# A change to a kernel

A Trainium2 kernel in raw Bass. Each change is traced through the code before it is run; then its result is given, and at the end why.

## The inputs

From the reference program:

~~~python
D_MODEL = 1024
BATCH = 1
SEQ = 512
DEPTH = 2
DEC_BATCH = 8
DEC_SEQ = 4
PAST_LEN = 4096
PAGE_SIZE = 128
N_MIXERS = 2
N_RET_LAYERS = (DEPTH + 1) // 2
N_DN_LAYERS = DEPTH // 2
RET_HEADS = 4
RET_DK = D_MODEL // RET_HEADS
RET_DV = 2 * RET_DK
RET_QW = RET_HEADS * RET_DK
RET_VW = RET_HEADS * RET_DV
RET_IN = 2 * RET_QW + 2 * RET_VW
RET_CHUNK = 128
DN_QK_HEADS = 8
DN_V_HEADS = 16
DN_DK = 128
DN_DV = 128
DN_QW = DN_QK_HEADS * DN_DK
DN_VW = DN_V_HEADS * DN_DV
DN_CONV_CH = 2 * DN_QW + DN_VW
DN_IN = DN_CONV_CH + DN_VW + 2 * DN_V_HEADS
DN_CONV_W = 4
DN_CHUNK = 64
N_EXPERTS = 16
N_GROUPS = 4
EXPERTS_PER_GROUP = N_EXPERTS // N_GROUPS
TOP_K = 2
GROUP_SCORE_K = 2
D_EXPERT = D_MODEL // 4
N_MOD = 6
ALPHA = (2.0 * DEPTH) ** 0.25
BETA_INIT = (8.0 * DEPTH) ** -0.25
LN_EPS = 1e-5
F32 = jnp.float32
kernel_name = "hybrid_retention_gdn_groupmoe_step"
~~~

The reference program's inputs, by name, type and shape:

~~~text
x_prompt: float32 [1, 512, 1024]
x_sample: float32 [8, 4, 1024]
state_ret: float32 [1, 8, 4, 256, 512]
state_dn: float32 [1, 8, 16, 128, 128]
state_conv: float32 [1, 8, 3, 4096]
c_prompt: float32 [1, 1024]
c_sample: float32 [8, 1024]
w_ada: float32 [2, 1024, 6144]
b_ada: float32 [2, 6144]
ln_g: float32 [2, 2, 1024]
ln_b: float32 [2, 2, 1024]
ret_w_in: float32 [1, 1024, 6144]
ret_gn_g: float32 [1, 512]
ret_w_out: float32 [1, 2048, 1024]
dn_w_in: float32 [1, 1024, 6176]
dn_conv_w: float32 [1, 4, 4096]
dn_a_log: float32 [1, 16]
dn_dt_bias: float32 [1, 16]
dn_norm_g: float32 [1, 128]
dn_w_out: float32 [1, 2048, 1024]
router_w: float32 [1024, 16]
router_b: float32 [16]
moe_w_gu: float32 [2, 16, 1024, 512]
moe_w_down: float32 [2, 16, 256, 1024]
~~~

## The kernel

This version passes the check below. Parts that the changes do not touch are left out, as marked.

~~~python
from contextlib import ExitStack
import numpy as np
import concourse.bass as bass
from concourse import mybir
F32 = mybir.dt.float32
I32 = mybir.dt.int32
U32 = mybir.dt.uint32
ALU = mybir.AluOpType
ACT = mybir.ActivationFunctionType
AX = mybir.AxisListType
P = 128
D = 1024
KD = D // P
SEQ, DECB, DECL = 512, 8, 4
NPT = SEQ // P
NS = DECB * DECL
NTOK = SEQ + NS
NT = NPT + 1
NMOD = 6
MODW = NMOD * D
W = 512
HEADS = 4
DK, DV = 256, 512
NE = 16
DE = 256
RING = 3
ALPHA = float((2.0 * 2) ** 0.25)
LN_EPS = 1e-5
# ... lines 29 to 34 stand in the diff
    return slice(P * t, P * t + rows(t))
class Chain:
    def __init__(self, eng, sem):
        self.eng, self.sem, self.n = eng, sem, 0
    def mark(self, ins):
        self.n += 1
        ins.then_inc(self.sem, 1)
        return self.n
# ... lines 43 to 45 left out
class Core:
    def __init__(self, nc, ctx, dram):
        self.nc, self.ctx, self.dram = nc, ctx, dram
# ... lines 49 to 53 left out
        self.ps = [ctx.enter_context(nc.psum_tensor(f"bank{i}", [P, W], F32)) for i in range(8)]
# ... lines 55 to 80 left out
    def sb(self, ctx, name, shape, dt=F32):
        return ctx.enter_context(self.nc.sbuf_tensor(name, shape, dt))
# ... lines 83 to 94 left out
    def bias_in(self, sp, n, to=None):
        l, col = n // (MODW // W), W * (n % (MODW // W))
        if to is None:
            if n > 4:
                sp.wait_ge(self.ada_out, 16 * (n - 4))
            to = self.res[:]
        src = self.dram["b_ada"][l, col:col + W].rearrange("(j o c) -> j o c", j=4, o=1).broadcast_to([4, NS, P])
        sp.dma_start(to, src).then_inc(self.ada_bias, 16)
    def modulation_out(self, sp, n, src=None):
# ... lines 104 to 106 left out
        to = self.dram["mod"][:, l * MODW + col:l * MODW + col + W].rearrange("r (j c) -> j r c", j=4)
# ... lines 108 to 116 left out
    def keep_modulation(self, dve, n, bank, to=None, last=None):
        to = self.res[:] if to is None else to
# ... lines 119 to 121 left out
class Stage:
    def __init__(self, core, name):
        self.core, self.name, self.sems, self.ctx = core, name, [], ExitStack()
    def __enter__(self):
        return self
    def sem(self, name):
        s = self.core.nc.alloc_semaphore(f"{self.name}_{name}")
        self.sems.append(s)
        return s
    def pool_sem(self, name):
        return self.core.nc.alloc_semaphore(f"{self.name}_{name}")
    def sb(self, name, shape, dt=F32):
        return self.core.sb(self.ctx, f"{self.name}_{name}", shape, dt)
# ... lines 135 to 146 left out
def setup_and_features(core):
    nc, d, ps = core.nc, core.dram, core.ps
    with Stage(core, "ada") as st:
# ... lines 150 to 159 left out
        def kept(eng, k):
            eng.wait_ge(s[("act_kept", "dve_kept")[k % 2]], k // 2 + 1)
        with nc.Block() as block:
# ... lines 163 to 217 left out
            def _(act):
# ... lines 219 to 227 left out
                act.activation(modT[:, 2:4, :], ps[6][:, 2 * P:4 * P].rearrange("p (n f) -> p n f", n=2), ACT.Identity,
                               bias=1.0).then_inc(s["modT_kept"], 1)
# ... lines 230 to 255 left out
        last = pe.matmul(bank[NS * j:NS * (j + 1), :], core.hT[:, k, SEQ:NTOK], core.ring[:, w % RING, k, :],
                         start=(k < 4), stop=(k >= 4), skip_group_check=True)
    return last
def turn_tile(pe, core, src, t, banks):
    n = rows(t)
    for k in range(KD):
        last = pe.transpose(core.ps[banks[k // 4]][:, (k % 4) * n:(k % 4 + 1) * n],
                            src[0:n, k * P:(k + 1) * P], core.ident[0:n, 0:n])
    return last
def keep_turned(act, core, t, banks, done, dst=None):
    n = rows(t)
    for half in range(2):
        to = core.hT[:, 4 * half:4 * half + 4, tok(t)] if dst is None else dst[:, 4 * half:4 * half + 4, 0:n]
        act.activation(to, core.ps[banks[half]][:, 0:4 * n].rearrange("p (k n) -> p k n", k=4),
                       ACT.Copy).then_inc(done, 1)
def retention(core):
    nc, d = core.nc, core.dram
    ps = core.ps
    H = HEADS
    UNITS = 3 * NT
    with Stage(core, "ret") as st:
        qk = st.sb("qk", [P, NT, W])
        turned = st.sb("turned", [P, 4, P])
# ... lines 279 to 299 left out
        oT = core.oT
# ... lines 301 to 326 left out
        with nc.Block() as block:
            @block.sync
            def _(sp):
                for to, name in ((cos, "c_cos"), (sin, "c_sin"), (dec, "c_dec"), (qdec, "c_qdec"), (kdec, "c_kdec"),
                                 (sdec, "c_sdec"), (seqmask, "c_seqmask")):
                    sp.dma_start(to[:], d[name]).then_inc(s["consts"], 16)
                sp.dma_start(dec_s[:], d["c_dec_s"]).then_inc(s["consts"], 16)
                sp.dma_start(kdec_s[:], d["c_kdec_s"]).then_inc(s["consts"], 16)
# ... lines 335 to 341 stand in the diff
                        sp.wait_ge(proj, u - 1)
                    for to in empty[share * (u - 2):share * (u - 1)] if u >= 2 else ():
                        sp.dma_start(to, og[:].rearrange("p a n -> p (a n)")).then_inc(s["zeros_out"], 16)
# ... lines 345 to 572 left out
            def _(dve):
                chain = Chain(dve, s["dsteps"])
                dve.wait_ge(s["consts"], 160)
                def project(h, b, t, u):
# ... lines 577 to 584 left out
                    bc = lambda tab: tab[0:n, t, :].unsqueeze(1).broadcast_to([n, 4, P])
# ... lines 586 to 593 left out
                    X = src.rearrange("p (s e) f -> p s e f", e=2)
# ... lines 595 to 604 left out
                def step(what, h, i):
                    n = rows(i)
                    if what == "turn":
# ... lines 608 to 611 left out
                        lo = 0 if i < NPT else P
# ... lines 613 to 661 left out
                    if what == "norm":
                        x, n = o_unit(h, i), rows(i)
                        dve.wait_ge(s["moments"], x + 1)
                        dve.wait_ge(s["gate_done"], x + 1)
# ... lines 666 to 672 stand in the diff
                        dve.wait_ge(s["rstd_done"], x + 1)
                        dve.wait_ge(s["o_done"], x + 1)
# ... lines 675 to 685 left out
def delta_gates(core, t, masks):
    nc, d, ps = core.nc, core.dram, core.ps
    with Stage(core, "gates") as st:
        wab, ab = st.sb("wab", [P, KD, 32]), st.sb("ab", [P, NT, 32])
        dt, al, rowmask = st.sb("dt", [P, 16]), st.sb("al", [P, 16]), st.sb("rowmask", [P, NT])
        x, e = st.sb("x", [P, NT, 16]), st.sb("e", [P, NT, 16])
        gseq = st.sb("gseq", [NS, DECB, 16])
        ones = st.sb("ones", [P, P])
# ... lines 694 to 813 left out
def delta(core, t, masks):
    nc, d, ps = core.nc, core.dram, core.ps
# ... lines 816 to 820 left out
    with Stage(core, "dn") as st:
# ... lines 822 to 829 left out
        T, TT, X = (st.sb(n, [P, 8, NS]) for n in ("T", "TT", "X"))
# ... lines 831 to 880 left out
        def group(g):
            x = NC * g
            out = [("SA", g)] + merge([("SB", g), ("SX", g), ("SP", g), ("S1", g, 0)], a_steps(x) + a_steps(x + 1), conv_steps(g),
                                      at={0: (0.15, 0.4, 0.65, 0.9), 2: (0.0, 0.35, 0.7)})
            out += merge(b_steps(2 * g), a_steps(x + 2) + a_steps(x + 3), s_state(g, 0)[1:],
                         s_state(g, 1) + [("SO", g), ("SN", g), ("SE", g)],
                         at={2: (0.05, 0.12, 0.2), 3: (0.55, 0.65, 0.72, 0.8, 0.86, 0.92, 0.98)})
            out += merge(b_steps(2 * g + 1), c_steps(x) + c_steps(x + 1))
            return out + c_steps(x + 2) + c_steps(x + 3)
        def schedule():
            for g in range(G + 1):
                steps = group(g - 1) if g else []
# ... lines 893 to 922 left out
        with nc.Block() as block:
# ... lines 924 to 1452 left out
            def _(dve):
# ... lines 1454 to 1463 left out
                def convolve(U):
                    g, b, c, half = unit(U)
# ... lines 1466 to 1473 left out
                    for k in range(1, 4):
                        ins = dve.scalar_tensor_tensor(y[:, 0:n], pre[:, F % 2, k:k + n], t.conv[:, ch, k:k + 1], y[:, 0:n],
# ... lines 1476 to 1559 left out
                def solve_step(what, p, l):
# ... lines 1561 to 1588 left out
                    if what == "P" and l == 4:
# ... lines 1590 to 1592 left out
                        for q in range(4):
                            ins = dve.tensor_tensor(TTf[quad(q), b, :, quad(q)], TT[quad(q)], f8(6, quad(q)), ALU.subtract)
# ... lines 1595 to 1607 left out
                def sample_step(what, g, l):
# ... lines 1609 to 1643 left out
                    if what == "S3":
                        hp, half = l
# ... lines 1646 to 1655 left out
                        for k in range(2):
                            for b in range(4 * half, 4 * half + 4):
                                ins = dve.scalar_tensor_tensor(SS[:, k, b, :], SS[:, k, b, :], t.egls[:, b, 2 * n + k:2 * n + k + 1],
# ... lines 1659 to 1675 left out
                def step(what, x, l):
                    chunk_step(what, x)
# ... lines 1678 to 1709 stand in the diff
                        core.bias_in(sp, n, res[:, n - late[0], :])
                    core.load(sp, core.ada_w[late[-1]])
                    sp.wait_ge(core.ada_done, late[-1] + 1)
                sp.wait_ge(planned, 1)
                for v in range(2):
                    e = plan.expert(sp, v)
# ... lines 1716 to 1723 left out
            def _(act):
                act.wait_ge(shifted, 1)
                act.activation(e[:], e[:], ACT.Exp).then_inc(exped, 1)
            @block.tensor
            def _(pe):
                if l == 0:
# ... lines 1730 to 1748 stand in the diff
                dve.tensor_tensor(e[:], logits[:], bc(mx[:], NE), ALU.subtract).then_inc(shifted, 1)
                dve.wait_ge(exped, 1)
                chain(dve.tensor_reduce(mx[:], e[:], AX.X, ALU.add))
                chain(dve.reciprocal(mx[:], mx[:]))
                chain(dve.tensor_tensor(probs[:], e[:], bc(mx[:], NE), ALU.mult))
# ... lines 1754 to 1758 left out
                chain(dve.tensor_reduce(gs[:].rearrange("p t g -> p (t g)"), pairs[:], AX.X, ALU.max))
                def first_best(values, weights, n, out):
                    chain(dve.tensor_reduce(mx[:], values, AX.X, ALU.max))
                    chain(dve.tensor_tensor(out, values, bc(mx[:], n), ALU.is_ge))
# ... lines 1763 to 1769 stand in the diff
                                             sel[:, t, :].rearrange("p (g e) -> p g e", g=4),
# ... lines 1771 to 1781 stand in the diff
                chain(dve.tensor_tensor(mx[:], w[:, 0, :], w[:, 1, :], ALU.add))
                chain(dve.reciprocal(mx[:], mx[:]))
                chain(dve.tensor_tensor(plan.weight[:], w[:], mx[:].unsqueeze(1).broadcast_to([P, 2, NT]), ALU.mult))
# ... lines 1785 to 1833 stand in the diff
            for v in range(2):
                step(v, v, 0, True)
            with eng.Fori(1, last + 1) as p:
                for v in range(2):
                    step(p * 2 + v, v, p, False)
            return last
# ... lines 1840 to 1862 stand in the diff
                    last = pe.transpose(ps[4 + k // 4][:, (k % 4) * P:(k % 4 + 1) * P], x[:, v, k * P:(k + 1) * P],
                                        core.ident[:, :])
                last.then_inc(s["turned"], 1)
            def up(pe, i, v, p, early):
                pe.wait_ge(s["xT_kept"], i * 2 + 2)
                pe.wait_ge(plan.gu_in[v], p * 16 + 16)
                if not early:
                    pe.wait_ge(s["a_done"], i - 1)
# ... lines 1871 to 1891 left out
            def _(pe):
# ... lines 1893 to 1899 left out
                pe.sem_inc(s["y_done"], 1)
                last = tiles(pe, step)
                down(pe, last * 2, 0, last + 1, False)
# ... lines 1903 to 1911 stand in the diff
                    eng.tensor_copy(y[:, v, W:D], ps[3][:, :]).then_inc(s["y_kept_dve"], 1)
            @block.scalar
            def _(act):
                def keep_a(i, v, early):
                    act.wait_ge(s["aT_turned"], i + 1)
                    if not early:
                        act.wait_ge(s["y_done"], i)
                    act.activation(aT[:, v], ps[6][:, 0:2 * P].rearrange("p (k n) -> p k n", k=2), ACT.Copy
                                   ).then_inc(s["aT_kept"], 1)
                def step(i, v, p, early):
                    act.wait_ge(s["turned"], i + 1)
                    if not early:
                        act.wait_ge(s["gu_done"], i - 1)
                    for h in range(2):
# ... lines 1926 to 1932 stand in the diff
                    if not early:
                        act.wait_ge(s["a_done"], i - 1)
# ... lines 1935 to 1969 stand in the diff
    with Stage(core, f"comb{l}") as st:
        ya, yb = st.sb("ya", [P, SLOTS, D]), st.sb("yb", [P, SLOTS, D])
        h = st.sb("h", [P, 2, D]) if more else ya
        r = Residual(core, st, l, 1, more)
        s = {n: st.sem(n) for n in ("steps", "y_used", "weighed", "turned", "kept")}
        for t in range(NT):
            s[f"got{t}"] = st.pool_sem(f"outputs_got{t}")
        late = range(16, 24)
        res = lambda n: core.oT[:, n - late[0], 0:P]
        with nc.Block() as block:
# ... lines 1980 to 1999 left out
            def _(pool):
                r.pchain = Chain(pool, r.psteps)
                def gather(t):
                    n, v = rows(t), t % SLOTS
                    if t >= SLOTS:
                        pool.wait_ge(s["y_used"], t - SLOTS + 1)
                    for j, to in ((0, ya), (1, yb)):
                        pool.indirect_dma_start(out=to[0:n, v, :], out_offset=None, in_=d["y_rows"],
                                                in_offset=bass.IndirectOffsetOnAxis(ap=plan.place[0:n, j, t:t + 1], axis=0)
                                                ).then_inc(s[f"got{t}"], 16)
# ... lines 2010 to 2057 left out
                        turn_tile(pe, core, h[:, t % 2, :], t, (2 * (t % 2), 2 * (t % 2) + 1)).then_inc(s["turned"], 1)
                    modulate(late[7])
            @block.scalar
            def _(act):
# ... lines 2062 to 2068 left out
                for t in range(NT):
                    if t + 2 < NT:
                        weigh(t + 2)
                    if more:
                        act.wait_ge(s["turned"], t + 1)
                        keep_turned(act, core, t, (2 * (t % 2), 2 * (t % 2) + 1), s["kept"])
# ... lines 2075 to 2080 stand in the diff
        self.dn_in = [core.nc.alloc_semaphore(f"experts_dn_in{l}_{v}") for v in range(2)]
        flat = core.ring[:].rearrange("p r k n -> p (r k n)")
        self.wgu = [flat[:, i * KD * W:(i + 1) * KD * W].rearrange("p (k n) -> p k n", k=KD) for i in range(2)]
        self.wdn = [flat[:, 2 * KD * W + i * 2 * D:2 * KD * W + (i + 1) * 2 * D].rearrange("p (k n) -> p k n", k=2)
# ... lines 2085 to 2090 stand in the diff
    def up_weights(self, sp, e, v):
        sp.dma_start(self.wgu[v], self.gu[:, bass.ds(e, 1)].rearrange("p e k f -> p (e k) f")).then_inc(self.gu_in[v], 16)
    def down_weights(self, sp, e, v):
        sp.dma_start(self.wdn[v], self.dn[:, bass.ds(e, 1)].rearrange("p e k f -> p (e k) f")).then_inc(self.dn_in[v], 16)
class Residual:
    def __init__(self, core, st, l, half, more):
        self.core, self.l, self.half, self.more = core, l, half, more
# ... lines 2098 to 2105 left out
        self.x_in = [st.sem(f"x_in{t}") for t in range(NT)]
        self.x_out = st.sem("x_out")
        self.moments, self.rstd_done, self.xn_used, self.x_done, self.h_done, self.psteps = (
            st.sem(n) for n in ("moments", "rstd_done", "xn_used", "x_done", "h_done", "psteps"))
# ... lines 2110 to 2113 left out
        for to, name in ((self.g, "ln_g"), (self.b, "ln_b")):
# ... lines 2115 to 2132 left out
        chain = self.pchain
# ... lines 2134 to 2138 left out
        x, chain = self.x[0:n, t, :], self.pchain
# ... lines 2140 to 2152 left out
    def join(self, dve, chain, t, pieces, y_taken):
# ... lines 2154 to 2160 left out
        for cols, y, scratch in pieces:
            ins = dve.scalar_tensor_tensor(scratch, self.gate[0:n, m, cols], 1.0, y, ALU.add, ALU.mult)
# ... lines 2163 to 2172 left out
    def finish(self, dve, chain, t, h):
        n, v, m = rows(t), t % 2, t // NPT
        x = self.x[0:n, t, :]
        dve.wait_ge(self.moments, t + 1)
        dve.wait_ge(self.rstd_done, t + 1)
        chain(dve.tensor_scalar(x, x, self.mom[0:n, v, 0:1], self.rstd[0:n, v, :], ALU.subtract, ALU.mult))
        if not self.more:
            dve.wait_ge(self.vec_in, self.vec_total)
            dve.tensor_tensor(x, x, self.g[0:n, :], ALU.mult).then_inc(self.xn_used, 1)
            return
# ... lines 2183 to 2197 stand in the diff
        blocks = [core.ring[:, (base + j) % RING] for j in range(3)] + [extra[:]]
        with nc.Block() as block:
            @block.sync
            def _(sp):
                for t in range(NT):
                    if l:
                        sp.dma_start(oT[:, :, tok(t)], d["oT"][:, :, tok(t)]).then_inc(oT_in[t], 16)
                    if t == 0:
                        sp.dma_start(extra[:], core.out_block(l, 3)).then_inc(s["extra_in"], 16)
                r.load(sp, x_from)
# ... lines 2208 to 2215 stand in the diff
                def weights(j):
                    if j < 3:
                        pe.wait_ge(*core.arrival(base + j))
                    else:
                        pe.wait_ge(s["extra_in"], 16)
                def route(t):
                    n = rows(t)
# ... lines 2223 to 2229 stand in the diff
                    else:
                        pe.wait_ge(s["rw_in"], 16)
                    for k in range(KD):
                        last = pe.matmul(ps[6][0:n, 0:NE], core.hT[:, k, tok(t)], rw[:, k, :],
                                         start=(k == 0), stop=(k == KD - 1))
                    last.then_inc(s["logits_done"], 1)
                for t in range(NT):
                    if t >= 2:
                        pe.wait_ge(s["y_taken"], 2 * (t - 1))
# ... lines 2239 to 2266 left out
            def _(dve):
                chain = Chain(dve, s["steps"])
                chain(dve.memset(logits[:], 0.0))
                taken = [s["y_taken"], 0]
                r.fold_vectors(dve, chain, scratch[:].rearrange("p c n -> p (c n)"))
                for t in range(NT):
                    n = rows(t)
# ... lines 2274 to 2280 stand in the diff
                for t in range(NT):
                    r.deviation(pool, t)
                    r.outputs(pool, t)
            @block.scalar
            def _(act):
                act.wait_ge(s["steps"], 1)
                for t in range(NT):
                    if t == NPT - 1:
                        for c in range(2):
                            act.wait_ge(s["parts_done"], c + 1)
# ... lines 2291 to 2300 left out
def constants():
# ... lines 2302 to 2320 left out
    ds = s[None, :] - s[:, None]
# ... lines 2322 to 2326 left out
    own = (s[:, None] // DECL == np.arange(DECB)[None, :])
# ... lines 2328 to 2331 left out
    c["c_cw4"] = np.tile(np.arange(4, 0, -1, dtype=f), (P, 1))
    c["c_cw16"] = np.tile(np.arange(NE, 0, -1, dtype=f), (P, 1))
    c["c_thr"] = np.tile(P * np.arange(NT, dtype=f), (P, 1))
    e = np.arange(NE)
    c["c_before"] = np.tile((e[None, :] < e[:, None])[None], (P, 1, 1)).astype(f)
# ... lines 2337 to 2348 stand in the diff
    c["c_own4"] = np.tile(own.astype(f), (4, 1))
    lv = [(r[:, None] // (2 * b) == r[None, :] // (2 * b)) & (r[:, None] // b % 2 == 1) & (r[None, :] // b % 2 == 0)
          for b in (1, 2, 4, 8, 16)]
    c["c_levels"] = np.tile(np.stack([-lv[0].astype(f)] + [m.T.astype(f) for m in lv[1:]], 1), (4, 1, 1)).astype(f)
# ... lines 2353 to 2356 left out
def build(nc, names, args, outs):
    d = dict(zip(names, args))
    (d["y_p"], d["y_s"], d["ret_p"], d["ret_s"], d["dn_p"], d["dn_s"], d["conv_p"], d["conv_s"]) = outs
    d["mod"] = nc.dram_tensor("mod_rows", [NS, 2 * MODW], F32).ap()
    d["oT"] = nc.dram_tensor("oT_spill", [P, 16, NTOK], F32).ap()
    d["G_rows"] = nc.dram_tensor("G_rows", [NT, 16, P], F32).ap()
# ... lines 2363 to 2369 stand in the diff
    d["x0"] = lambda t: xp[P * t:P * (t + 1), :] if t < NPT else xs
    wi = d["ret_w_in"][0].rearrange("(k p) n -> p k n", p=P)
    wo = [d[n][0].rearrange("(k p) n -> p k n", p=P) for n in ("ret_w_out", "dn_w_out")]
    every = slice(0, KD)
# ... lines 2374 to 2383 left out
    with ExitStack() as ctx:
        core = Core(nc, ctx, d)
        core.out_block = lambda l, j: wo[l][:, 8 * (j // 2):8 * (j // 2) + 8, W * (j % 2):W * (j % 2) + W]
        setup_and_features(core)
        with ExitStack() as mid:
            core.oT = core.sb(mid, "oT", [P, 16, NTOK])
            retention(core)
            moe_half(core, 0, mid, d["x0"], d["x1"], d["x2"], True)
        with ExitStack() as mid:
            tables = Gates(core, mid)
# ... lines 2394 to 2398 left out
            delta_gates(core, tables, masks)
            delta(core, tables, masks)
        with ExitStack() as mid:
            core.oT = core.sb(mid, "oT2", [P, 16, NTOK])
            y_to = lambda t: d["y_p"].rearrange("o s d -> (o s) d")[tok(t), :] if t < NPT else d["y_s"].rearrange("b s d -> (b s) d")
# ... lines 2404 to 2414 stand in the diff
    wi = d["dn_w_in"][0].rearrange("(k p) n -> p k n", p=P)
    every, out = slice(0, KD), []
    for g in range(HEADS):
        out.append([(every, slice(0, W), wi[:, :, 2048 + W * g:2048 + W * (g + 1)])])
        out.append([(every, slice(0, DE), wi[:, :, DE * g:DE * (g + 1)]),
# ... lines 2420 to 2436 left out
    for i, (shape, dtype) in enumerate(_OUTS):
# ... lines 2438 to 2442 left out
~~~

## The check

Each version is built for the chip and then run in the instruction-level simulator with its race detector on. The run must end, and the outputs must be finite and agree with the reference within bounds. A version can fail by a data race, a semaphore race, a deadlock, NaN or inf, wrong values, a read of memory that it has not written, or a refusal by the build. The simulator fills memory that was never written with NaN and refuses most reads of bytes that still belong to an earlier tile. The race detector takes semaphore waits and drains, with what follows from them, as order. Queue order serves between TensorE's matmuls and transposes, except in the row-tile case below; on another engine it does not order a compute instruction's write after an earlier compute instruction's read, whatever the distance. It also counts as data races, when nothing orders them, two engines on one PSUM bank and 32-partition quadrant, reads included; two matmuls from different row tiles of one tiling mode into one bank and quadrant; and two Pool instructions in which different Q7 cores both read or both write the same 16 partitions, the cores being counted from each operand's start partition. A wait on an engine's compute instruction covers its earlier compute instructions. Most reads of SBUF or PSUM bytes last written under another tensor's name are refused, padding included.

## Change 1, to the kernel above

~~~diff
--- before.py
+++ after.py
@@ -29,6 +29,8 @@
 RMS_EPS = 1e-6
 MAXT = (2 * NTOK) // P + NE
 MINT = (2 * NTOK) // P
+ROUTE = (("strict", P), ("cw4", 4), ("cw16", NE), ("thr", NT), ("before", NE * NE), ("tiles", MAXT), ("rowmask", NT),
+         ("ones", P), ("lane", P), ("edges", MAXT + 1), ("token", NT))
 def rows(t):
     return P if t < NPT else NS
 def tok(t):
@@ -335,7 +337,6 @@
                 sp.dma_start(gn[:], d["ret_gn_g"].broadcast_to([P, DV])).then_inc(s["consts"], 16)
                 sp.wait_ge(s["zeroed"], 1)
                 empty = [d["y_rows"][P * i:P * (i + 1), :] for i in range(MINT, MAXT)]
-                empty += [d["rows"][P * i:P * (i + 1), :] for i in range(MAXT)]
                 share = -(-len(empty) // (UNITS - 2))
                 def clear_rows(u):
                     if 2 <= u < UNITS:
@@ -666,7 +667,7 @@
                         if x >= 2:
                             dve.wait_ge(s["oT_ps"], x - 1)
                         if x == 0:
-                            dve.wait_ge(s["zeros_out"], 16 * (2 * MAXT - MINT))
+                            dve.wait_ge(s["zeros_out"], 16 * (MAXT - MINT))
                         dve.scalar_tensor_tensor(og[0:n, x % 2, :], ps[6 + x % 2][0:n, :], mom[0:n, x % 2, 0:1],
                                                  gate[0:n, h % 2, i, :], ALU.subtract, ALU.mult
                                                  ).then_inc(s["o_done"], 1)
@@ -1678,32 +1679,31 @@
                     solve_step(what, x, l)
                     sample_step(what, x, l)
                 follow(lambda U: None, step, convolve)
-def routing(core, l, hk, logits, plan):
+def routing(core, l, logits, plan):
     nc, d, ps = core.nc, core.dram, core.ps
     with Stage(core, f"route{l}") as st:
         f = lambda name, *shape: st.sb(name, [P, *shape])
-        strict, bias, cw4, cw16, thr, before, tiles, rowmask, ones = (
-            f("strict", P), f("bias", NE), f("cw4", 4), f("cw16", NE), f("thr", NT), f("before", NE, NE),
-            f("tiles", MAXT), f("rowmask", NT), f("ones", P))
+        at = np.cumsum([0] + [n for _, n in ROUTE]).tolist()
+        strict, cw4, cw16, thr, before, tiles, rowmask, ones, lane, edges, token = (
+            plan.tables[:, a:b] for a, b in zip(at, at[1:]))
+        before = before.rearrange("p (e c) -> p e c", e=NE)
+        bias = plan.bias
+        slot, over, hi, lo = f("slot", 2 * NT), f("over", 2 * NT, MAXT + 1), f("hi", 2 * NT), f("lo", 2 * NT)
+        own, at_lane = f("own", 2 * NT, MAXT), f("at_lane", 2 * NT, P)
         mx, e, probs, sel = f("mx", NT), f("e", NT, NE), f("probs", NT, NE), f("sel", NT, NE)
         pairs, gs, geq = f("pairs", NT * 4, 6), f("gs", NT, 4), f("geq", NT, 4)
         one = [f("one0", NT, NE), f("one1", NT, NE)]
-        t16, both, dest, w = f("t16", NT, NE), f("both", NT, NE), f("dest", NT, NE), f("w", 2, NT)
+        t16, both, dest, w = f("t16", NT, NE), f("both", NT + 1, NE), f("dest", NT, NE), f("w", 2, NT)
         cmp5, nt, start, t256 = f("cmp5", NE, NT), f("nt", NE), f("start", NE), f("t256", NE, NE)
         end, exp_t, exp_f = f("end", NE), f("exp_t", MAXT, NE), f("exp_f", MAXT + 1)
-        consts, steps, shifted, exped, both_done, rank_done, placed, planned = (
-            st.sem(n) for n in ("consts", "steps", "shifted", "exped", "both_done", "rank_done", "placed", "planned"))
-        sent = st.pool_sem("rows_sent")
+        steps, shifted, exped, both_done, rank_done, planned, lanes_done, source_ps, sourced = (
+            st.sem(n) for n in ("steps", "shifted", "exped", "both_done", "rank_done", "planned", "lanes_done", "source_ps",
+                                "sourced"))
         late = range(10, 16)
         res = st.sb("res", [P, 6, P]) if l == 0 else None
         with nc.Block() as block:
             @block.sync
             def _(sp):
-                for to, name in ((strict, "c_strict"), (cw4, "c_cw4"), (cw16, "c_cw16"), (thr, "c_thr"),
-                                 (before, "c_before"), (tiles, "c_tiles"), (rowmask, "c_rowmask"), (ones, "c_ones")):
-                    sp.dma_start(to[:], d[name]).then_inc(consts, 16)
-                sp.dma_start(bias[:], d["router_b"].rearrange("(o e) -> o e", o=1).broadcast_to([P, NE])
-                             ).then_inc(consts, 16)
                 if l == 0:
                     core.load(sp, core.ada_w[late[0]] + RING - 1)
                     for n in late:
@@ -1730,19 +1730,25 @@
                     for n in late[:4]:
                         core.modulate(pe, n, ps[n - late[0] + 1])
                 pe.wait_ge(both_done, 1)
-                for t in range(NT + 1):
-                    out = ps[0][:, t * NE:(t + 1) * NE]
-                    for u in range(min(t + 1, NT)):
-                        last = pe.matmul(out, strict[:, :] if u == t else ones[:, :], both[:, u, :],
-                                         start=(u == 0), stop=(u == min(t, NT - 1)))
+                pe.matmul(ps[0][:, 0:(NT + 1) * NE], strict, both[:], start=True, stop=False)
+                for u in range(NT):
+                    last = pe.matmul(ps[0][:, (u + 1) * NE:(NT + 1) * NE], ones,
+                                     both[:, u:u + 1, :].broadcast_to([P, NT - u, NE]), start=False, stop=(u == NT - 1))
                 last.then_inc(rank_done, 1)
                 if l == 0:
                     for n in late[4:]:
                         core.modulate(pe, n, ps[n - late[0] + 1])
+                for j in range(2):
+                    pe.wait_ge(lanes_done, j + 1)
+                    for i in range(NT * j, NT * (j + 1)):
+                        n = rows(i % NT)
+                        last = pe.matmul(ps[7][:, 0:MAXT], at_lane[0:n, i, :], own[0:n, i, :], start=(i == 0),
+                                         stop=(i == 2 * NT - 1))
+                last.then_inc(source_ps, 1)
             @block.vector
             def _(dve):
                 chain = Chain(dve, steps)
-                dve.wait_ge(consts, 16 * 9)
+                chain.mark(dve.memset(both[:, NT, :], 0.0))
                 bc = lambda a, n: a.unsqueeze(2).broadcast_to([P, a.shape[1], n])
                 row = lambda a, n: a.unsqueeze(1).broadcast_to([P, n, a.shape[1]])
                 chain(dve.tensor_reduce(mx[:], logits[:], AX.X, ALU.max))
@@ -1763,7 +1769,7 @@
                     chain(dve.tensor_tensor(out, out, row(weights, NT), ALU.mult))
                     chain(dve.tensor_reduce(mx[:], out, AX.X, ALU.max))
                     chain(dve.tensor_tensor(out, out, bc(mx[:], n), ALU.is_equal))
-                first_best(gs[:], cw4[:], 4, geq[:])
+                first_best(gs[:], cw4, 4, geq[:])
                 chain(dve.tensor_scalar(geq[:], geq[:], 1e30, -1e30, ALU.mult, ALU.add))
                 for t in range(NT):
                     last = dve.tensor_tensor(sel[:, t, :].rearrange("p (g e) -> p g e", g=4),
@@ -1771,11 +1777,11 @@
                                              geq[:, t, :].unsqueeze(2).broadcast_to([P, 4, 4]), ALU.add)
                     chain.mark(last)
                 dve.wait_ge(steps, chain.n)
-                first_best(sel[:], cw16[:], NE, one[0][:])
+                first_best(sel[:], cw16, NE, one[0][:])
                 chain(dve.scalar_tensor_tensor(sel[:], one[0][:], -2e30, sel[:], ALU.mult, ALU.add))
-                first_best(sel[:], cw16[:], NE, one[1][:])
-                chain(dve.tensor_tensor(both[:], one[0][:], one[1][:], ALU.add))
-                dve.tensor_tensor(both[:], both[:], bc(rowmask[:], NE), ALU.mult).then_inc(both_done, 1)
+                first_best(sel[:], cw16, NE, one[1][:])
+                chain(dve.tensor_tensor(both[:, 0:NT], one[0][:], one[1][:], ALU.add))
+                dve.tensor_tensor(both[:, 0:NT], both[:, 0:NT], bc(rowmask, NE), ALU.mult).then_inc(both_done, 1)
                 for j in range(2):
                     chain(dve.tensor_tensor(t16[:], probs[:], one[j][:], ALU.mult))
                     chain(dve.tensor_reduce(w[:, j, :], t16[:], AX.X, ALU.add))
@@ -1785,49 +1791,56 @@
                 dve.wait_ge(rank_done, 1)
                 chain(dve.tensor_copy(dest[:], ps[0][:, 0:NT * NE].rearrange("p (t e) -> p t e", t=NT)))
                 chain(dve.tensor_copy(nt[:], ps[0][:, NT * NE:(NT + 1) * NE]))
-                chain(dve.tensor_tensor(cmp5[:], bc(nt[:], NT), row(thr[:], NE), ALU.is_gt))
+                chain(dve.tensor_tensor(cmp5[:], bc(nt[:], NT), row(thr, NE), ALU.is_gt))
                 chain(dve.tensor_reduce(nt[:], cmp5[:], AX.X, ALU.add))
-                chain(dve.tensor_tensor(t256[:], row(nt[:], NE), before[:], ALU.mult))
+                chain(dve.tensor_tensor(t256[:], row(nt[:], NE), before, ALU.mult))
                 chain(dve.tensor_reduce(start[:], t256[:], AX.X, ALU.add))
                 chain(dve.tensor_tensor(end[:], start[:], nt[:], ALU.add))
                 chain(dve.tensor_scalar(start[:], start[:], float(P), None, ALU.mult))
                 chain(dve.tensor_tensor(dest[:], dest[:], row(start[:], NT), ALU.add))
                 for j in range(2):
                     chain(dve.tensor_tensor(t16[:], dest[:], one[j][:], ALU.mult))
-                    chain(dve.tensor_reduce(w[:, j, :], t16[:], AX.X, ALU.add))
-                dve.tensor_copy(plan.place[:], w[:]).then_inc(placed, 1)
-                chain(dve.tensor_tensor(exp_t[:], row(end[:], MAXT), bc(tiles[:], NE), ALU.is_le))
+                    chain(dve.tensor_reduce(slot[:, NT * j:NT * (j + 1)], t16[:], AX.X, ALU.add))
+                chain.mark(dve.tensor_copy(plan.place[:].rearrange("p j t -> p (j t)"), slot[:]))
+                chain(dve.tensor_tensor(exp_t[:], row(end[:], MAXT), bc(tiles, NE), ALU.is_le))
                 chain(dve.tensor_reduce(exp_f[:, 0:MAXT], exp_t[:], AX.X, ALU.add))
                 chain(dve.tensor_scalar(exp_f[:, 0:MAXT], exp_f[:, 0:MAXT], float(NE - 1), None, ALU.min))
-                chain(dve.tensor_scalar(exp_t[:, 0:MAXT // 2, 0:1], tiles[:].rearrange("p (a b) -> p a b", b=2)[:, :, 0:1],
+                chain(dve.tensor_scalar(exp_t[:, 0:MAXT // 2, 0:1], tiles.rearrange("p (a b) -> p a b", b=2)[:, :, 0:1],
                                         end[:, NE - 1:NE], None, ALU.is_lt))
                 chain(dve.tensor_reduce(exp_f[:, MAXT:MAXT + 1], exp_t[:, 1:MAXT // 2, 0:1].rearrange("p a b -> p (a b)"),
                                         AX.X, ALU.add))
                 dve.tensor_copy(plan.experts[:], exp_f[0:1, :]).then_inc(planned, 1)
+                chain(dve.tensor_tensor(over[:], bc(slot[:], MAXT + 1), row(edges, 2 * NT), ALU.is_ge))
+                chain(dve.tensor_reduce(hi[:], over[:], AX.X, ALU.add))
+                chain.mark(dve.tensor_tensor(own[:], over[:, :, 0:MAXT], over[:, :, 1:MAXT + 1], ALU.subtract))
+                chain(dve.scalar_tensor_tensor(lo[:], hi[:], -float(P), slot[:], ALU.mult, ALU.add))
+                chain(dve.tensor_scalar(lo[:], lo[:], float(P), None, ALU.add))
+                for j in range(2):
+                    r = slice(NT * j, NT * (j + 1))
+                    chain.mark(dve.tensor_tensor(own[:, r, :], own[:, r, :], bc(token, MAXT), ALU.mult))
+                    chain.mark(dve.tensor_tensor(at_lane[:, r, :], bc(lo[:, r], P), row(lane, NT), ALU.is_equal))
+                    dve.wait_ge(steps, chain.n)
+                    dve.sem_inc(lanes_done, 1)
+                dve.wait_ge(source_ps, 1)
+                dve.tensor_copy(plan.source[:], ps[7][:, 0:MAXT]).then_inc(sourced, 1)
                 if l == 0:
                     for n in late:
                         core.keep_modulation(dve, n, ps[n - late[0] + 1], res[:, n - late[0], :], late[-1])
             @block.gpsimd
             def _(pool):
-                pool.wait_ge(placed, 1)
-                for t in range(NT):
-                    for j in range(2):
-                        pool.indirect_dma_start(
-                            out=d["rows"], out_offset=bass.IndirectOffsetOnAxis(ap=plan.place[0:rows(t), j, t:t + 1], axis=0),
-                            in_=hk[0:rows(t), t, :], in_offset=None).then_inc(sent, 16)
-                pool.wait_ge(sent, 16 * 2 * NT)
+                pool.wait_ge(sourced, 1)
+                for v in range(2):
+                    plan.gather(pool, v, v)
 def experts(core, l, plan):
     nc, d, ps = core.nc, core.dram, core.ps
     wgu, wdn = plan.wgu, plan.wdn
     with Stage(core, f"exp{l}") as st:
-        x, xT = st.sb("x", [P, 2, D]), st.sb("xT", [P, 2, KD, P])
+        x, xT = plan.x, st.sb("xT", [P, 2, KD, P])
         sg, a, aT = st.sb("sg", [P, 2, DE]), st.sb("a", [P, 2, DE]), st.sb("aT", [P, 2, 2, P])
         y = st.sb("y", [P, 2, D])
-        names = ("x_in0", "x_in1", "turned", "xT_kept", "gu_done", "silu_done",
-                 "a_done", "aT_turned", "aT_kept", "y_done", "y_kept_act", "y_kept_dve", "y_free")
+        names = ("turned", "xT_kept", "gu_done", "silu_done",
+                 "a_done", "aT_turned", "aT_kept", "y_done", "y_kept_act", "y_kept_dve", "y_out0", "y_out1", "stores")
         s = {n: st.sem(n) for n in names}
-        s["y_out0"], s["y_out1"] = st.pool_sem("expert_rows_out0"), st.pool_sem("expert_rows_out1")
-        xr = d["rows"].rearrange("(s p) n -> p s n", p=P)
         yr = d["y_rows"].rearrange("(s p) n -> p s n", p=P)
         def tiles(eng, step, first=0):
             last = eng.value_load(plan.experts[0:1, MAXT:MAXT + 1], min_val=1, max_val=MAXT // 2 - 1)
@@ -1840,23 +1853,30 @@
         with nc.Block() as block:
             @block.sync
             def _(sp):
-                for v in range(2):
-                    sp.dma_start(x[:, v, :], xr[:, v:v + 1, :]).then_inc(s[f"x_in{v}"], 16)
+                def keep_rows(i, v):
+                    sp.wait_ge(s["y_kept_act"], i + 2)
+                    sp.wait_ge(s["y_kept_dve"], i + 2)
+                    sp.sem_inc(s["stores"], 1)
+                    sp.dma_start(yr[:, bass.ds(i, 1), :], y[:, v, :]).then_inc(s[f"y_out{v}"], 16)
                 def step(i, v, p, early):
                     if early:
                         return
                     e, e1 = plan.expert(sp, i), plan.expert(sp, i - 1)
-                    sp.wait_ge(s["turned"], i - 1)
-                    sp.dma_start(x[:, v, :], xr[:, bass.ds(i, 1), :]).then_inc(s[f"x_in{v}"], 16)
                     sp.wait_ge(s["gu_done"], i - 1)
                     plan.up_weights(sp, e, v)
                     sp.wait_ge(s["y_done"], i - 1)
                     plan.down_weights(sp, e1, 1 - v)
+                    keep_rows(i - 2, v)
                 last = tiles(sp, step)
                 sp.wait_ge(s["y_done"], last * 2 + 1)
                 plan.down_weights(sp, plan.expert(sp, last * 2 + 1), 1)
+                for v in range(2):
+                    keep_rows(last * 2 + v, v)
+                for v in range(2):
+                    sp.wait_ge(s[f"y_out{v}"], last * 16 + 32)
+                    sp.sem_inc(s["stores"], 1)
             def turn(pe, i, v, p, early):
-                pe.wait_ge(s[f"x_in{v}"], p * 16 + 16)
+                pe.wait_ge(plan.x_in[v], p * 16 + 16)
                 if not (early and v == 0):
                     pe.wait_ge(s["xT_kept"], i * 2)
                 for k in range(KD):
@@ -1903,9 +1923,9 @@
                 turn_a(pe, last * 2 + 1, 1, False)
                 down(pe, last * 2 + 1, 1, last + 1, False)
                 pe.nop()
-            def y_keep(eng, i, v, half):
+            def y_keep(eng, i, v, half, p1):
                 eng.wait_ge(s["y_done"], i + 2)
-                eng.wait_ge(s["y_free"], i + 1)
+                eng.wait_ge(s[f"y_out{v}"], p1 * 16)
                 if half == 0:
                     eng.activation(y[:, v, 0:W], ps[2][:, :], ACT.Copy).then_inc(s["y_kept_act"], 1)
                 else:
@@ -1926,7 +1946,7 @@
                         act.activation(xT[:, v, 4 * h:4 * h + 4, :], ps[4 + h][:, :].rearrange("p (k n) -> p k n", k=4),
                                        ACT.Copy).then_inc(s["xT_kept"], 1)
                     if not early:
-                        y_keep(act, i - 2, v, 0)
+                        y_keep(act, i - 2, v, 0, p)
                     if not early or v == 1:
                         keep_a(i - 1, 1 - v, early)
                     act.wait_ge(s["gu_done"], i + 1)
@@ -1935,35 +1955,33 @@
                     act.activation(sg[:, v, :], ps[v][:, 0:DE], ACT.Silu).then_inc(s["silu_done"], 1)
                 act.sem_inc(s["y_kept_act"], 1)
                 last = tiles(act, step)
-                y_keep(act, last * 2, 0, 0)
+                y_keep(act, last * 2, 0, 0, last + 1)
                 keep_a(last * 2 + 1, 1, False)
-                y_keep(act, last * 2 + 1, 1, 0)
+                y_keep(act, last * 2 + 1, 1, 0, last + 1)
                 act.nop()
             @block.vector
             def _(dve):
                 def step(i, v, p, early):
                     if not early:
-                        y_keep(dve, i - 2, v, 1)
+                        y_keep(dve, i - 2, v, 1, p)
                     dve.wait_ge(s["silu_done"], i + 1)
                     if not early:
                         dve.wait_ge(s["aT_turned"], i - 1)
                     dve.tensor_tensor(a[:, v, :], ps[v][:, DE:2 * DE], sg[:, v, :], ALU.mult).then_inc(s["a_done"], 1)
                 dve.sem_inc(s["y_kept_dve"], 1)
                 last = tiles(dve, step)
-                y_keep(dve, last * 2, 0, 1)
-                y_keep(dve, last * 2 + 1, 1, 1)
+                y_keep(dve, last * 2, 0, 1, last + 1)
+                y_keep(dve, last * 2 + 1, 1, 1, last + 1)
                 dve.nop()
             @block.gpsimd
             def _(pool):
-                pool.sem_inc(s["y_free"], 2)
+                for v in range(2):
+                    pool.sem_inc(s[f"y_out{v}"], 16)
                 last = pool.value_load(plan.experts[0:1, MAXT:MAXT + 1], min_val=1, max_val=MAXT // 2 - 1)
-                with pool.Fori(0, last + 1) as p:
+                with pool.Fori(1, last + 1) as p:
                     for v in range(2):
-                        pool.wait_ge(s["y_kept_act"], p * 2 + (v + 2))
-                        pool.wait_ge(s["y_kept_dve"], p * 2 + (v + 2))
-                        pool.dma_start(yr[:, bass.ds(p * 2 + v, 1), :], y[:, v, :]).then_inc(s[f"y_out{v}"], 16)
-                        pool.wait_ge(s[f"y_out{v}"], p * 16 + 16)
-                        pool.sem_inc(s["y_free"], 1)
+                        pool.wait_ge(s["turned"], p * 2 + (v - 1))
+                        plan.gather(pool, p * 2 + v, v)
 def combine(core, l, plan, x_from, x_to, more):
     nc, d, ps = core.nc, core.dram, core.ps
     SLOTS = 3 if more else NT
@@ -2075,6 +2093,15 @@
 class Plan:
     def __init__(self, core, ctx, l):
         self.place = core.sb(ctx, f"place{l}", [P, 2, NT], U32)
+        self.tables = core.sb(ctx, f"tables{l}", [P, sum(n for _, n in ROUTE)])
+        self.bias = core.sb(ctx, f"router_bias{l}", [P, NE])
+        self.source = core.sb(ctx, f"source{l}", [P, MAXT], U32)
+        self.x = core.sb(ctx, f"expert_x{l}", [P, 2, D])
+        self.tokens = core.sb(ctx, f"tokens{l}", [P, 2], U32)
+        self.gathers = core.nc.alloc_semaphore(f"gathers{l}")
+        self.tokens_done = core.nc.alloc_semaphore(f"tokens_done{l}")
+        self.x_in = [core.nc.alloc_semaphore(f"expert_x_in{l}_{v}") for v in range(2)]
+        self.h_rows = core.dram["h_rows"]
         self.weight = core.sb(ctx, f"weight{l}", [P, 2, NT])
         self.experts = core.sb(ctx, f"experts{l}", [1, MAXT + 1], I32)
         self.gu_in = [core.nc.alloc_semaphore(f"experts_gu_in{l}_{v}") for v in range(2)]
@@ -2085,6 +2112,15 @@
                     for i in range(2)]
         self.gu = core.dram["moe_w_gu"][l].rearrange("e (k p) f -> p e k f", p=P)
         self.dn = core.dram["moe_w_down"][l].rearrange("e (k p) n -> p e k n", p=P)
+    def gather(self, pool, i, v):
+        tokens = self.source[:, v:v + 1]
+        if not isinstance(i, int):
+            tokens = self.tokens[:, v:v + 1]
+            pool.tensor_copy(tokens, self.source[:, bass.ds(i, 1)]).then_inc(self.tokens_done, 1)
+            pool.wait_ge(self.tokens_done, i - 1)
+            pool.sem_inc(self.gathers, 1)
+        pool.indirect_dma_start(out=self.x[:, v, :], out_offset=None, in_=self.h_rows,
+                                in_offset=bass.IndirectOffsetOnAxis(ap=tokens, axis=0)).then_inc(self.x_in[v], 16)
     def expert(self, sp, i):
         return sp.value_load(self.experts[0:1, i:i + 1] if isinstance(i, int) else self.experts[0:1, bass.ds(i, 1)],
                              min_val=0, max_val=NE - 1)
@@ -2183,15 +2219,16 @@
         dve.tensor_tensor(h, x, self.scale[0:n, m, :], ALU.mult).then_inc(self.xn_used, 1)
         dve.wait_ge(self.xn_used, t + 1)
         dve.tensor_tensor(h, h, self.shift[0:n, m, :], ALU.add).then_inc(self.h_done, 1)
-def mixer_end(core, l, oT, x_from, x_to, hk, logits):
+def mixer_end(core, l, oT, x_from, x_to, plan, logits):
     nc, d, ps = core.nc, core.dram, core.ps
     with Stage(core, f"end{l}") as st:
         extra = st.sb("extra", [P, KD, W])
         scratch = st.sb("scratch", [P, 2, W])
         parts = st.sb("parts", [P, 2, W])
         rw = st.sb("rw", [P, KD, NE])
+        hk = st.sb("hk", [P, 3, D])
         r = Residual(core, st, l, 0, True)
-        names = ("parts_done", "parts_kept", "extra_in", "rw_in", "y_done", "y_taken", "steps", "turned", "kept", "logits_done", "logits_kept")
+        names = ("h_out0", "h_out1", "h_out2", "tables_in", "parts_done", "parts_kept", "extra_in", "rw_in", "y_done", "y_taken", "steps", "turned", "kept", "logits_done", "logits_kept")
         s = {n: st.sem(n) for n in names}
         oT_in = [st.sem(f"oT_in{t}") for t in range(NT)]
         base = core.mix[l][12]
@@ -2208,8 +2245,16 @@
                 r.gates(sp)
                 r.vectors(sp)
                 sp.dma_start(rw[:], d["router_w"].rearrange("(k p) e -> p k e", p=P)).then_inc(s["rw_in"], 16)
+                sp.dma_start(plan.tables[:], d["c_route"]).then_inc(s["tables_in"], 16)
+                sp.dma_start(plan.bias[:], d["router_b"].rearrange("(o e) -> o e", o=1).broadcast_to([P, NE])
+                             ).then_inc(s["tables_in"], 16)
                 for t in range(NT):
+                    sp.wait_ge(r.h_done, t + 1)
+                    sp.dma_start(d["h_rows"][tok(t), :], hk[0:rows(t), t % 3, :]).then_inc(s[f"h_out{t % 3}"], 16)
                     r.store(sp, t, x_to)
+                sp.wait_ge(s["tables_in"], 32)
+                for v in range(3):
+                    sp.wait_ge(s[f"h_out{v}"], 16 * ((NT + 2 - v) // 3))
                 r.stored(sp)
             @block.tensor
             def _(pe):
@@ -2223,7 +2268,7 @@
                     pe.wait_ge(r.h_done, t + 1)
                     if t:
                         pe.wait_ge(s["kept"], 2 * t)
-                    turn_tile(pe, core, hk[:, t, :], t, (4, 5)).then_inc(s["turned"], 1)
+                    turn_tile(pe, core, hk[:, t % 3, :], t, (4, 5)).then_inc(s["turned"], 1)
                     pe.wait_ge(s["kept"], 2 * (t + 1))
                     if t:
                         pe.wait_ge(s["logits_kept"], t)
@@ -2274,7 +2319,10 @@
                     dve.wait_ge(s["y_done"], 2 * (t + 1))
                     r.join(dve, chain, t, [(slice(c * W, (c + 1) * W), ps[2 * (t % 2) + c][0:n, :], scratch[0:n, c, :])
                                            for c in range(2)], taken)
-                    r.finish(dve, chain, t, hk[0:n, t, :])
+                    if t >= 3:
+                        dve.wait_ge(s["turned"], t - 2)
+                        dve.wait_ge(s[f"h_out{t % 3}"], 16 * (t // 3))
+                    r.finish(dve, chain, t, hk[0:n, t % 3, :])
             @block.gpsimd
             def _(pool):
                 r.pchain = Chain(pool, r.psteps)
@@ -2337,12 +2385,19 @@
     c["c_tiles"] = np.tile(np.arange(MAXT, dtype=f), (P, 1))
     c["c_rowmask"] = np.ones((P, NT), f)
     c["c_rowmask"][NS:, NPT] = 0
+    c["c_ones"] = np.ones((P, P), f)
+    c["c_lane"] = np.tile(np.arange(P, dtype=f), (P, 1))
+    c["c_edges"] = np.tile(P * np.arange(MAXT + 1, dtype=f), (P, 1))
+    c["c_token"] = (i[:, None] + P * np.arange(NT)[None, :]).astype(f)
+    c["c_route"] = np.concatenate([c["c_" + name].reshape(P, n) for name, n in ROUTE], 1)
+    for name, _ in ROUTE:
+        if name not in ("rowmask", "ones"):
+            del c["c_" + name]
     c["c_own"] = own.astype(f)
     c["c_incl"] = (i[:, None] <= i[None, :]).astype(f)
     c["c_incl_s"] = ((s[:, None] <= s[None, :]) & same).astype(f)
     c["c_same"] = same.astype(f)
     r = np.arange(NS)
-    c["c_ones"] = np.ones((P, P), f)
     c["c_ident4"] = np.tile(np.eye(NS, dtype=f), (4, 1))
     c["c_incl4"] = np.tile(c["c_incl_s"], (4, 1))
     c["c_lower4"] = np.tile(((r[None, :] < r[:, None]) & same).astype(f), (4, 1))
@@ -2363,7 +2418,7 @@
     for name in ("x1", "x2", "x3"):
         x = nc.dram_tensor(name + "_rows", [NTOK, D], F32).ap()
         d[name] = lambda t, x=x: x[tok(t), :]
-    d["rows"] = nc.dram_tensor("expert_rows", [MAXT * P, D], F32).ap()
+    d["h_rows"] = nc.dram_tensor("token_rows", [NTOK, D], F32).ap()
     d["y_rows"] = nc.dram_tensor("expert_outputs", [MAXT * P, D], F32).ap()
     xp = d["x_prompt"].rearrange("o s d -> (o s) d")
     xs = d["x_sample"].rearrange("b s d -> (b s) d")
@@ -2404,11 +2459,10 @@
             moe_half(core, 1, mid, d["x2"], d["x3"], y_to, False)
 def moe_half(core, l, mid, x_from, x_mid, x_to, more):
     d = core.dram
-    hk = core.sb(mid, f"hk{l}", [P, NT, D])
     logits = core.sb(mid, f"logits{l}", [P, NT, NE])
-    mixer_end(core, l, core.oT, x_from, x_mid, hk, logits)
     plan = Plan(core, mid, l)
-    routing(core, l, hk, logits, plan)
+    mixer_end(core, l, core.oT, x_from, x_mid, plan, logits)
+    routing(core, l, logits, plan)
     experts(core, l, plan)
     combine(core, l, plan, x_mid, x_to, more)
 def d_dn(d):
~~~

### Trace

1. Hunks, in order.
- `ROUTE` lists eleven tables.
- Retention drops the zeroing of `rows`; the wait becomes `16 * (MAXT - MINT)`.
- `routing` takes its tables from `plan.tables`, ranks with six matmuls into bank 0, and builds `over`, `own`, `at_lane`, then `plan.source` through bank 7. Pool gathers tiles 0 and 1.
- `experts` uses `plan.x`; SP stores `y`; `y_out{v}` replaces `y_free`; Pool gathers later tiles.
- `Plan` gains tables, bias, source, x, tokens and semaphores.
- `mixer_end` keeps three `hk` slots and stores `h_rows`.
- Constants gain `c_route`; DRAM `rows` becomes `h_rows`; `Plan` is built earlier.

2. Retention. MAXT = 1088//128 + 16 = 24 and MINT = 8, so `empty` holds 16 slices. UNITS = 15, share = ceil(16/13) = 2, so u = 2..9 sends all. Total 256 = 16·(24−8). The count agrees. `rows` has no reader left: `xr` is gone.

3. `hk` ring in `mixer_end`. Does DVE overwrite a slot still in use? At t = 3, `dve.wait_ge(s["turned"], t - 2)` wants 1 (tile 0 transposed) and `h_out0` ≥ 16 (tile 0 stored). At t = 4: turned ≥ 2, `h_out1` ≥ 16. Each `h_out` has one DMA in flight, since the second store needs the h written after that wait. Final SP waits: v=0 7//3 = 2 (tiles 0, 3), v=1 2 (tiles 1, 4), v=2 1 (tile 2). The 32-row tile 4 is covered.
Could SP hold DVE for ever? SP issues h store t before `r.store(sp, t, x_to)`. `finish(4)` needs SP past `r.store(0)`, which depends on tile 0's output, and no printed line makes that depend on a later tile. The body of `r.store` is left out.

4. Tables. Both loads raise `tables_in`, and SP waits for the full 32 inside the stage; routing reads in a later Block. Widths 128+4+16+5+256+24+5+128+128+25+5 = 724, and `c_route` concatenates the same list. `before` reshapes to 256 and is viewed back as 16×16. Whether a deleted constant is used in a hidden line cannot be seen.

5. Space. In `mixer_end` the change is +12288 for `hk` and about 11436 for the plan (2896 + 8192 + 64 + 96 + small), against −20480: about +3.2 KB. Residual's and Core's buffers are left out, so the total cannot be formed. Routing and experts shrink, because the 20480 bytes leave the outer scope.

6. Ranks. The first matmul with `start=True` covers columns 0:96 with `strict` @ `both`, so all 96 columns of the bank are overwritten and their bits set. For u = 0, `ones` adds both[0] to blocks 1..5; u = 4 adds both[4] to block 5. Block t gets strict·both[t] plus all earlier tiles; block 5 gets strict·0 plus everything, the expert count. Is both[:, 5] written? `chain.mark(dve.memset(both[:, NT, :], 0.0))` precedes `both_done` on DVE, and a wait covers earlier instructions. One group is open in bank 0, so the Trainium skill's PSUM rule about a second first matmul clearing bits is not met. The 2-D output against a 3-D moving operand has 96 = 6·16 elements, and 16·(5−u) later; nothing printed shows a shape refusal. The stop lands on only the last 16 columns; the group checker is not printed either.

7. Inverse map. For slot 300: over is 1 at edges 0, 128, 256, so hi = 3, lo = 300 − 384 + 128 = 44, and own is 1 at column 2. Correct. Product: out[lane, tile] = sum of at_lane·own·token, each slot having at most one token, so 0..543. Unfilled slots give 0, a valid row. Tile 4 uses `0:n` with n = 32, so partitions 32..127 with junk slots stay out. Those K=32 matmuls (i = 4, 9) all sit at row tile 0, and the others are full-height, so no two row tiles of one mode meet. All write M = 128.

8. Order of these. `own` subtraction is marked, and the two following `chain` calls come before the multiply. For each j DVE waits `steps` at `chain.n`, then `sem_inc(lanes_done, 1)`, so both operands have landed. PE waits j+1. DVE reads bank 7 after `source_ps`; for l = 0 the modulation uses banks 1..6, leaving 7 free. PE has its late modulations before the lane wait, and DVE keeps them after, as their order was against the plan computation; no cycle is visible.

9. First gathers. Pool waits `sourced`, then uses `self.source[:, v:v+1]`. `h_rows` landed in the previous stage. `x_in[v]` reaches 16, which `turn` wants at p = 0. All buffers belong to `Plan`, so stage exit frees none.

10. Pool loop, p = 1. i = 2: `turned` ≥ 1 (tile 0 read from slot 0, after gather 0 landed); copy source column 2 to `tokens[:, 0:1]`, `tokens_done` = 1, wait i − 1 = 1. i = 3: turned ≥ 2, tokens_done ≥ 2. p = 2, i = 4: turned ≥ 3; tile 2's transpose followed `x_in[0]` ≥ 32, so gather 2 has finished reading its token column and slot 0 is free. Is the copy-to-DMA order closed? Yes, by the wait on the Pool instruction itself. The last trip gathers 2·last+1, matching PE. The copy uses 128 partitions from 0 on both sides, so each Q7 core stays on its own.

11. Output stores. y_kept starts at 1; after tile j it is j+2, what `keep_rows(j)` awaits. `y_out0`: Pool adds 16; tile 0's keep at p1 = 1 wants 16, tile 2's at p1 = 2 wants 32 (tile 0 stored), the last wants (last+1)·16. SP finally wants last·16+32 = 16 + 16·(last+1), all stores.
Can two increments meet one wait? The first DMA on `y_out0` follows both engines' keeps of tile 0, which follow Pool's 16; the store of tile 2 follows the waits at 32. So no increment is early. The Trainium skill's DMA page asks for a dedicated semaphore that is 0 at the first DMA; here it is already 16. The DMA only adds to it, so the arithmetic holds, but this departs from that rule.

12. Does SP stall? Step i sends up weights for i and down weights for i−1, then waits for y of i−2. That y needs down weights of i−2, sent in step i−1 (tile 0's among left-out routing lines). ACT's keep of i−2 needs turned ≥ i+1 and gu_done ≥ i−1; gathers depend on `turned` alone. At i = 2: y 0 needs no later SP act. At the end SP sends the last down weights before the two stores. No cycle closes. `stores` and `gathers` have no waiter.

13. Weighing. No certain fault was found. Residual risks are the group that stops on part of its columns, the pre-loaded `y_out` and the unformable space total. The riskiest new access is Pool's rewrite of `tokens[:, v]` and `x[:, v]` under an earlier gather, closed by `pool.wait_ge(s["turned"], p * 2 + (v - 1))`. The forecast is a pass.

Verdict before the run: it passes the check (chance of passing: 75 in 100).

### Result

The version passed the check. It also gave the right result on a Trainium2 chip.

## Why change 1 passed

A near version deadlocked:

~~~text
DeadlockException: Deadlock detected!
simulate(): machine quiescent with 22 timeline(s) still parked — deadlock:
  core 0 I-2103: parked on SemWait { wait: SyncWait { sync_type: semaphore, id: 104, ant_name: Some("proj_done0"), wait_mode: sem_ge_imm, wait_value: Some(22), wait_reg: None }, receive_overhead_ns: 8 }
  core 0 I-2306: parked on SemWait { wait: SyncWait { sync_type: semaphore, id: 130, ant_name: Some("ret_vg_taken"), wait_mode: sem_ge_imm, wait_value: Some(17), wait_reg: None }, receive_overhead_ns: 35 }
[cut]
~~~

From that version to this one (the hunks that bear on the fault; 5 others are left out):

~~~diff
--- before.py
+++ after.py
@@ -668,5 +668,5 @@
                             dve.wait_ge(s["oT_ps"], x - 1)
                         if x == 0:
-                            dve.wait_ge(s["zeros_out"], 16 * (2 * MAXT - MINT))
+                            dve.wait_ge(s["zeros_out"], 16 * (MAXT - MINT))
                         dve.scalar_tensor_tensor(og[0:n, x % 2, :], ps[6 + x % 2][0:n, :], mom[0:n, x % 2, 0:1],
                                                  gate[0:n, h % 2, i, :], ALU.subtract, ALU.mult
~~~

The place most easily broken is the wait left behind when its DMAs go. The change drops `empty += [d["rows"][P * i:P * (i + 1), :] for i in range(MAXT)]`, which supplied 24 of the 40 zeroing stores in retention. The remaining list, `range(MINT, MAXT)`, has 16 slices, and each raises `zeros_out` by 16, so the semaphore ends at 256. The passing version waits for `16 * (MAXT - MINT)` = 256, which is met exactly.

The near version kept `16 * (2 * MAXT - MINT)` = 640. That value was right in the kernel before the change, where the 24 `rows` stores still ran. With them gone, DVE stops at its first `norm` step, `x == 0`, and never marks `o_done`.

The message fits: the simulator went quiescent with 22 timelines parked, and the two shown wait on `proj_done0` ≥ 22 and `ret_vg_taken` ≥ 17, both apparently retention semaphores. The excerpt is cut and shows no wait on `zeros_out`, so these are likely the engines queued behind DVE. The deciding rule comes from the code: a wait must not ask for more than its increments add up to.

The near version was not run on a chip.

The trace in hindsight. The forecast was right. Step 2 decided it: it recounted 16 slices, 256 increments and 16·(24−8), the equality that the near version breaks with 640. The result settles the doubts in steps 5, 6 and 11: the space fits, the check accepts the group that stops on part of its columns, and `y_out` already at 16 before its first DMA passes the simulator and gave the right result on the chip. Steps 3, 4, 5 and 12 rested partly on left-out lines (`r.store`, hidden uses of constants, Residual's and Core's buffers, tile 0's down weights). Step 13 named the `tokens` and `x` rewrite as riskiest, and the run that passed exercised that place, but no printed run shows what happens without its wait.

To carry over. When a change removes some of the DMAs that raise a semaphore, recount the increments that remain and compare them with every wait on that semaphore, including waits on another engine far from the removed lines.
